# A change to a kernel

A Trainium2 kernel in Tile. Each change is traced through the code before it is run; then its result is given, and at the end why.

## The inputs

From the reference program:

~~~python
D_MODEL = 2048
BATCH = 1
SEQ = 256
DEPTH = 1
D_MIX = D_MODEL
D_LRU = D_MIX // 2
D_SC = D_MIX - D_LRU
N_LRU_HEADS = 8
LRU_HEAD_DIM = D_LRU // N_LRU_HEADS
N_SC_HEADS = 8
LRU_CONV_WIDTH = 4
SC_CONV_WIDTH = 3
LRU_C = 8.0
D_FF = 5632
FFN_RESIDUAL_SCALE = 0.5
NORM_EPS = 1e-6
D_IN_PROJ = 2 * D_LRU + 3 * D_SC
kernel_name = "hawk_shortconv_macaron_hybrid"
_drawn_inputs = setup_inputs
def setup_inputs(seed: int = 0) -> dict:
    key = jax.random.key(seed)
    ks = jax.random.split(key, 32)
    f32 = jnp.float32
    def normal(k, shape, fan_in):
        return jax.random.normal(k, shape, f32) * (fan_in ** -0.5)
    def gain(k, shape):
        return 1.0 + 0.02 * jax.random.normal(k, shape, f32)
    def small(k, shape):
        return 0.01 * jax.random.normal(k, shape, f32)
    L = DEPTH
    a0 = jax.random.uniform(ks[13], (L, D_LRU), f32, 0.9, 0.999) ** (1.0 / LRU_C)
    lru_lambda = jnp.log(a0) - jnp.log1p(-a0)
    return {
        "x": jax.random.normal(ks[0], (BATCH, SEQ, D_MODEL), f32),
        "ffn1_norm": gain(ks[1], (L, D_MODEL)),
        "ffn1_w_gate": normal(ks[2], (L, D_MODEL, D_FF), D_MODEL),
        "ffn1_w_up": normal(ks[3], (L, D_MODEL, D_FF), D_MODEL),
        "ffn1_w_down": normal(ks[4], (L, D_FF, D_MODEL), D_FF),
        "mix_norm": gain(ks[5], (L, D_MODEL)),
        "w_in": normal(ks[6], (L, D_MODEL, D_IN_PROJ), D_MODEL),
        "lru_conv_w": normal(ks[7], (L, LRU_CONV_WIDTH, D_LRU), LRU_CONV_WIDTH),
        "lru_conv_b": small(ks[8], (L, D_LRU)),
        "lru_w_a": normal(ks[9], (L, N_LRU_HEADS, LRU_HEAD_DIM, LRU_HEAD_DIM), LRU_HEAD_DIM),
        "lru_b_a": small(ks[10], (L, N_LRU_HEADS, LRU_HEAD_DIM)),
        "lru_w_i": normal(ks[11], (L, N_LRU_HEADS, LRU_HEAD_DIM, LRU_HEAD_DIM), LRU_HEAD_DIM),
        "lru_b_i": small(ks[12], (L, N_LRU_HEADS, LRU_HEAD_DIM)),
        "lru_lambda": lru_lambda,
        "sc_conv_w": normal(ks[14], (L, SC_CONV_WIDTH, D_SC), SC_CONV_WIDTH),
        "lru_out_norm": gain(ks[15], (L, D_LRU)),
        "sc_out_norm": gain(ks[16], (L, D_SC)),
        "w_out": normal(ks[17], (L, D_MIX, D_MODEL), D_MIX),
        "ffn2_norm": gain(ks[18], (L, D_MODEL)),
        "ffn2_w_gate": normal(ks[19], (L, D_MODEL, D_FF), D_MODEL),
        "ffn2_w_up": normal(ks[20], (L, D_MODEL, D_FF), D_MODEL),
        "ffn2_w_down": normal(ks[21], (L, D_FF, D_MODEL), D_FF),
        "final_norm": gain(ks[22], (D_MODEL,)),
    }
def setup_inputs(seed=0):
    import zlib
    import numpy as np
    out = dict(_drawn_inputs(seed))
    spreads = {}
    factors = {'ffn1_norm': 4.861,
     'lru_b_a': 49.762,
     'lru_b_i': 30.866,
     'lru_out_norm': 109.378,
     'sc_out_norm': 110.947,
     'ffn2_norm': 27.404,
     'final_norm': 22.639}
    for name, (base, spread) in spreads.items():
        noise = np.random.default_rng([zlib.crc32(name.encode()), seed]).standard_normal(out[name].shape)
        drawn = base * np.exp(spread * noise) if base else spread * noise
        out[name] = __import__('jax').numpy.asarray(drawn.astype(out[name].dtype))
    for name, factor in factors.items():
        out[name] = (out[name] * factor).astype(out[name].dtype)
    return out
~~~

## The kernel

This version passes the check below.

~~~python
import math
from collections import deque
from contextlib import ExitStack
import concourse.bass as bass
import concourse.tile as tile
from concourse import mybir
from concourse._compat import with_exitstack
from concourse.masks import make_identity
F32 = mybir.dt.float32
F32R = mybir.dt.float32r
AF = mybir.ActivationFunctionType
ALU = mybir.AluOpType
AX = mybir.AxisListType
P = 128
D = 2048
S = 256
FF = 5632
NT = S // P
KD = D // P
KF = FF // P
CW = 512
NC_D = D // CW
UK = 4
NH = 8
EPS = 1e-6
SQRT_FLOOR = 2.0**-114
class Engine:
    pinned = False
    def __init__(self, tc, engine):
        self.tc, self.engine = tc, engine
    def __getattr__(self, name):
        def call(*args, **kwargs):
            ins = getattr(self.engine, name)(*args, **kwargs)
            return self.tc.keep_in_program_order(ins) if Engine.pinned else ins
        return call
@with_exitstack
def hybrid_block(ctx: ExitStack, tc: tile.TileContext, a: dict, out: bass.AP):
    nc = tc.nc
    Engine.pinned = False
    dve, act, pe = (Engine(tc, e) for e in (nc.vector, nc.scalar, nc.tensor))
    x = a["x"][0]
    out = out[0]
    pending = deque()
    owed = [0.0]
    def defer(cost, fn):
        pending.append((cost, fn))
    def flush():
        while pending:
            pending.popleft()[1]()
    def pump(budget):
        owed[0] = min(owed[0], 0.0) + budget
        while pending and owed[0] > 0:
            cost, fn = pending.popleft()
            fn()
            owed[0] -= cost
    const = ctx.enter_context(tc.tile_pool(name="const", bufs=1))
    raws = ctx.enter_context(tc.tile_pool(name="raws", bufs=3))
    splits = ctx.enter_context(tc.tile_pool(name="splits", bufs=2))
    bigs = ctx.enter_context(tc.tile_pool(name="bigs", bufs=10))
    work = ctx.enter_context(tc.tile_pool(name="work", bufs=2))
    psum = ctx.enter_context(tc.tile_pool(name="psum", bufs=8, space=bass.MemoryType.PSUM))
    def bank(name):
        return psum.tile([P, 512], F32, tag="ps", name=name)
    def f32(ap):
        return ap.bitcast(F32)
    xres = const.tile([P, NT, D], F32, name="xres")
    def load_x(c):
        cs = slice(c * CW, (c + 1) * CW)
        nc.sync.dma_start(xres[:, :, cs], x[:, cs].rearrange("(t p) d -> p t d", p=P))
    ident = const.tile([P, P], F32, name="ident")
    make_identity(nc, ident)
    ones = const.tile([P, P], F32, name="ones")
    dve.memset(ones, 1.0)
    vec = {}
    def load_vectors(group, name, engine):
        n = sum(g[2] for g in group)
        rows = const.tile([n, P], F32, name=f"rows_{name}")
        cols = const.tile([P, n], F32, name=f"cols_{name}")
        at = 0
        for key, ap, k in group:
            engine.dma_start(rows[at : at + k, :], ap.rearrange("(r p) -> r p", p=P))
            vec[key] = cols[:, at : at + k]
            at += k
        def turn():
            pv = bank(f"pv_{name}")
            pe.transpose(pv[:, :n], rows, ident[:n, :n])
            dve.tensor_copy(cols, pv[:, :n])
        return turn
    first_turn = load_vectors([("ffn1_norm", a["ffn1_norm"][0], 16)], "first", nc.sync)
    load_x(0)
    first_turn()
    turns = [
        load_vectors(
            [
                ("mix_norm", a["mix_norm"][0], 16),
                ("ffn2_norm", a["ffn2_norm"][0], 16),
                ("lru_lambda", a["lru_lambda"][0], 8),
                ("lru_conv_b", a["lru_conv_b"][0], 8),
                ("lru_b_a", a["lru_b_a"][0].rearrange("h d -> (h d)"), 8),
                ("lru_b_i", a["lru_b_i"][0].rearrange("h d -> (h d)"), 8),
                ("lru_out_norm", a["lru_out_norm"][0], 8),
                ("sc_out_norm", a["sc_out_norm"][0], 8),
            ],
            "many",
            nc.gpsimd,
        ),
        load_vectors(
            [
                ("lru_conv_w", a["lru_conv_w"][0].rearrange("k d -> (k d)"), 32),
                ("sc_conv_w", a["sc_conv_w"][0].rearrange("k d -> (k d)"), 24),
            ],
            "conv",
            nc.gpsimd,
        ),
    ]
    def big(name):
        return bigs.tile([P, UK, 2 * S], F32R, tag="big", name=name)
    extra = []
    turn_of = {"raw": 0, "split": 0, "hold": False}
    def load(src, name, pieces=((0, UK),), loaded=None, kept=False):
        if kept is None and extra and not turn_of["hold"]:
            turn_of["raw"] += 1
            kept = turn_of["raw"] % 5 > 2
        if kept:
            raw = extra[0].tile([P, UK, CW], F32, tag="kept", name=f"raw_{name}", bufs=2)
        else:
            raw = raws.tile([P, UK, CW], F32, tag="raw", name=f"raw_{name}")
        for i, e in pieces:
            nc.sync.dma_start(raw[:, i:e, :], src[i * P : e * P].rearrange("(j p) c -> p j c", p=P))
            if loaded:
                loaded(i)
        return raw
    def parts_of(raw, name, pieces=((0, 2), (2, UK)), split=None):
        pool, bufs = splits, 2
        if extra:
            turn_of["split"] += 1
            if turn_of["split"] % 3 == 0:
                pool, bufs = extra[0], 1
        hi = pool.tile([P, UK, CW], F32R, tag="hi", name=f"hi_{name}", bufs=bufs)
        lo = pool.tile([P, UK, CW], F32R, tag="lo", name=f"lo_{name}", bufs=bufs)
        for i, e in pieces:
            if split:
                split(i)
            act.copy(hi[:, i:e, :], raw[:, i:e, :])
            if split:
                dve.tensor_tensor(lo[:, i:e, :], raw[:, i:e, :], f32(hi[:, i:e, :]), op=ALU.subtract)
        if not split:
            dve.tensor_tensor(lo, raw, f32(hi), op=ALU.subtract)
        return [(hi[:, j, :], lo[:, j, :]) for j in range(UK)]
    def unit(src, name):
        return parts_of(load(src, name, kept=None), name)
    def stationary(tile, t):
        return [(tile[:, j, t * P : (t + 1) * P], tile[:, j, S + t * P : S + (t + 1) * P]) for j in range(UK)]
    def multiply(targets, blk, apart=False):
        more = dict(skip_group_check=True) if apart else {}
        for ps, st, begin, _ in targets:
            for j in range(UK):
                pe.matmul(ps, st[j][0], blk[j][0], start=begin and j == 0, stop=False, **more)
                pe.matmul(ps, st[j][1], blk[j][0], start=False, stop=False, **more)
        for ps, st, _, end in targets:
            for j in range(UK):
                pe.matmul(ps, st[j][0], blk[j][1], start=False, stop=end and j == UK - 1, **more)
    class Norm:
        def __init__(self, name, gain):
            self.name, self.gain = name, gain
            self.xT = [None] * (KD // UK)
            self.ss = work.tile([P, NT, NC_D], F32, tag="ss", name=f"ss_{name}")
        def squares(self, c):
            for t in range(NT):
                junk = work.tile([P, CW], F32, tag="junk", name=f"junk_{self.name}_{c}_{t}", bufs=1)
                act.activation(
                    junk, xres[:, t, c * CW : (c + 1) * CW], AF.Square, accum_out=self.ss[:, t, c : c + 1]
                )
        def turn(self, ks):
            for k in ks:
                pt = bank(f"pt_{self.name}_{k}")[:, :S]
                for t in range(NT):
                    pe.transpose(pt[:, t * P : (t + 1) * P], xres[:, t, k * P : (k + 1) * P], ident)
                g = self.gain[:, k : k + 1]
                if k % UK == 0:
                    self.xT[k // UK] = big(f"xT_{self.name}_{k // UK}")
                xT = self.xT[k // UK][:, k % UK, :]
                hi, lo = xT[:, :S], xT[:, S:]
                act.activation(hi, pt, AF.Copy, scale=g)
                dve.scalar_tensor_tensor(lo, pt, g, f32(hi), op0=ALU.mult, op1=ALU.subtract)
        def later(self, c):
            defer(1.6, lambda: self.turn(range(4 * c, 4 * c + 4)))
            defer(0.1, lambda: self.squares(c))
        def factor(self):
            tot = work.tile([P, NT], F32, tag="tot", name=f"tot_{self.name}")
            dve.reduce_sum(tot, self.ss, axis=AX.X)
            self.r = inv_sqrt(tot, D, self.name)
        def rows(self):
            pb = bank(f"pb_{self.name}")
            for t in range(NT):
                dg = work.tile([P, P], F32, tag="diag", name=f"diag_{self.name}_{t}", bufs=1)
                dve.tensor_scalar(dg, ident, self.r[:, t : t + 1], None, op0=ALU.mult)
                pe.matmul(pb[:, t * P : (t + 1) * P], ones, dg, start=True, stop=True)
            self.bc = work.tile([P, S], F32, tag="bc", name=f"bc_{self.name}")
            dve.tensor_copy(self.bc, pb[:, :S])
    def inv_sqrt(tot, n, name, w=NT):
        def t(tag):
            return work.tile([P, w], F32, tag=f"{tag}{w}", name=f"{tag}_{name}")
        v, s, y, q, r = (t(tag) for tag in "vsyqr")
        dve.tensor_scalar(v, tot, 1.0 / n, EPS, op0=ALU.mult, op1=ALU.add)
        act.activation(s, v, AF.Sqrt)
        dve.reciprocal(y, s)
        dve.tensor_tensor(q, y, y, op=ALU.mult)
        dve.tensor_tensor(q, q, v, op=ALU.mult)
        dve.tensor_scalar(q, q, -0.5, 1.5, op0=ALU.mult, op1=ALU.add)
        dve.tensor_tensor(r, y, q, op=ALU.mult)
        return r
    def columns(w, c0, xT, name):
        ps = [bank(f"ps_{name}_{f}") for f in range(4)]
        for u in range(KD // UK):
            blk = unit(w[u * UK * P : (u + 1) * UK * P, c0 : c0 + CW], f"{name}_{u}")
            for j in range(UK):
                hi, lo = blk[j]
                x = xT[u][:, j, :]
                for f in range(4):
                    fs = slice(f * P, (f + 1) * P)
                    begin, end = u == 0 and j == 0, u == KD // UK - 1 and j == UK - 1
                    pe.matmul(ps[f], hi[:, fs], x, start=begin, stop=False)
                    pe.matmul(ps[f][:, :S], lo[:, fs], x[:, :S], start=False, stop=end)
            pump(1.5)
        return ps
    def product(w, c, us, y, name, stagger=False, between=None):
        ps = [bank(f"ps_{name}_{t}") for t in range(NT)]
        cs = slice(c * CW, (c + 1) * CW)
        late = []
        for i, u in enumerate(us):
            blk = unit(w[u * UK * P : (u + 1) * UK * P, cs], f"{name}_{u}")
            begin, end = i == 0, i == len(us) - 1
            if stagger and i >= len(us) - 2:
                late.append((u, blk, begin, end))
            else:
                multiply([(ps[t], stationary(y(u), t), begin, end) for t in range(NT)], blk)
            if between:
                between(i)
            pump(1.5)
        for t in range(NT):
            for u, blk, begin, end in late:
                multiply([(ps[t], stationary(y(u), t), begin, end)], blk)
        return ps
    def seven_of(x0, x1, v, spare, parts):
        a11, a12, a21, a22 = v[0, 0], v[0, 1], v[1, 0], v[1, 1]
        dve.tensor_tensor(spare, a21, a22, op=ALU.add)
        dve.tensor_tensor(a21, a11, a21, op=ALU.subtract)
        dve.tensor_tensor(a11, spare, a11, op=ALU.subtract)
        dve.tensor_tensor(a12, a12, a11, op=ALU.subtract)
        sf = {0: stationary(x0, 0), 1: stationary(x1, 0), 3: stationary(x1, 1)}
        for (i, q), (hi, lo) in zip(((4, spare), (5, a11), (6, a21), (2, a12)), parts):
            act.copy(hi, q)
            dve.tensor_tensor(lo, q, f32(hi), op=ALU.subtract)
            sf[i] = [(hi[:, j, :], lo[:, j, :]) for j in range(UK)]
        return sf
    def quad(tile):
        return tile.rearrange("p (j c) -> p j c", j=UK)
    def seven(w, rows, c0, sf, xs, name, keep, between=None):
        a, c, e, d = (bank(f"ps_{name}_{n}") for n in "aced")
        def get(u, n, kept=False):
            src = w[u * UK * P : (u + 1) * UK * P, c0 + n * CW : c0 + (n + 1) * CW]
            return load(src, f"{name}_{u}{n}", kept=kept)
        (r0, r1), two = rows, len(xs) > 1
        w11, w12 = get(r0, 0, True), get(r0, 1, True)
        b2, w22 = get(xs[0][0], 1), get(r1, 1)
        b3 = get(xs[1][0], 1) if two else None
        a2, w21 = get(xs[0][0], 0), get(r1, 0)
        a3 = get(xs[1][0], 0) if two else None
        def snap(ps, n):
            s = keep(f"{n}_{name}")
            act.copy(s, ps)
            return s
        def product_of(i, raw, ps, begin=False, end=True):
            multiply([(ps, sf[i], begin, end)], parts_of(raw, f"{name}_p{i}"), True)
        def usual(i, raw, n, *targets):
            blk = parts_of(raw, f"{name}_x{i}{n}")
            multiply([(ps, stationary(xs[i][1], t), b, z) for ps, t, b, z in targets], blk, True)
        product_of(0, w11, a, True)
        s1 = snap(a, "s1")
        dve.tensor_tensor(w11, w12, w11, op=ALU.subtract)
        product_of(4, w11, c, True)
        s5 = snap(c, "s5")
        usual(0, b2, 1, (e, 1, True, not two), (c, 0, False, False))
        dve.tensor_tensor(w11, w22, w11, op=ALU.subtract)
        product_of(5, w11, a)
        u2 = snap(a, "u2")
        if between:
            between()
        if two:
            usual(1, b3, 1, (e, 1, False, True), (c, 0, False, False))
        dve.tensor_tensor(w12, w22, w12, op=ALU.subtract)
        product_of(6, w12, a)
        u3 = snap(a, "u3")
        product_of(2, w22, c)
        usual(0, a2, 0, (d, 0, True, False), (a, 1, False, False))
        dve.tensor_tensor(w11, w21, w11, op=ALU.subtract)
        product_of(3, w11, a, end=not two)
        if two:
            usual(1, a3, 0, (a, 1, False, True), (d, 0, False, False))
        product_of(1, w21, d)
        dve.tensor_tensor(u3, u3, s5, op=ALU.add)
        dve.tensor_tensor(u3, e, u3, op=ALU.add)
        dve.tensor_tensor(u2, c, u2, op=ALU.add)
        dve.tensor_tensor(s1, d, s1, op=ALU.add)
        return {(1, 1): u3, (0, 1): u2, (1, 0): a, (0, 0): s1}
    def ffn(tag, norm, after, opening=None):
        with tc.tile_pool(name=f"ffn{tag}", bufs=1) as fp:
            extra.append(fp)
            turn_of["hold"] = True
            wg, wu, wd = (a[f"ffn{tag}_w_{s}"][0] for s in ("gate", "up", "down"))
            def keep(name, dt=F32):
                return fp.tile([P, CW], dt, tag="keep", name=name, bufs=13)
            hidden = {}
            turned = {}
            waiting = []
            def turn_hidden(u, t, h, again):
                if u not in hidden:
                    hidden[u] = big(f"h{tag}_{u}")
                pt = bank(f"ph{tag}_{u}_{t}")
                for j in range(UK):
                    pe.transpose(pt[:, j * P : (j + 1) * P], h[:, j * P : (j + 1) * P], ident)
                pt = pt.rearrange("p (j c) -> p j c", j=UK)
                hi = hidden[u][:, :, t * P : (t + 1) * P]
                lo = hidden[u][:, :, S + t * P : S + (t + 1) * P]
                act.copy(hi, pt)
                dve.tensor_tensor(lo, pt, f32(hi), op=ALU.subtract)
                if again:
                    act.copy(quad(h), pt)
                    turned[u, t] = quad(h)
            def settle():
                while waiting:
                    turn_hidden(*waiting.pop(0))
            if opening:
                Engine.pinned = True
                pg = opening(wg)
                Engine.pinned = False
                flush()
            else:
                pg = product(wg, 0, range(4), norm.xT.__getitem__, f"g{tag}_0")
                flush()
            norm.factor()
            norm.rows()
            sg = [keep(f"sg{tag}_0_{t}") for t in range(NT)]
            for t in range(NT):
                act.activation(sg[t], pg[t], AF.Silu, scale=norm.r[:, t : t + 1])
            vs = [fp.tile([P, UK, 2, S], F32, tag="kept", name=f"v{tag}_{i}", bufs=2) for i in range(2)]
            vs = [vs[u // 2][:, :, u % 2, :] for u in range(4)]
            bcs = norm.bc.unsqueeze(1).to_broadcast([P, UK, S])
            xs = []
            for u in range(4):
                x = f32(norm.xT[u])
                dve.tensor_tensor(vs[u], x[:, :, :S], x[:, :, S:], op=ALU.add)
                dve.tensor_tensor(vs[u], vs[u], bcs, op=ALU.mult)
                xs.append(big(f"x{tag}_{u}"))
                act.copy(xs[u][:, :, :S], vs[u])
                dve.tensor_tensor(xs[u][:, :, S:], vs[u], f32(xs[u][:, :, :S]), op=ALU.subtract)
                if u == 1:
                    pair = [big(f"xs{tag}_{i}") for i in range(2)]
                    sf = seven_of(
                        xs[0], xs[1], {(t, i): vs[i][:, :, t * P : (t + 1) * P] for t in range(NT) for i in range(2)},
                        quad(keep(f"spare{tag}")),
                        [(b[:, :, o : o + P], b[:, :, o + P : o + S]) for b in pair for o in (0, S)],
                    )
            xs = list(enumerate(xs))[2:]
            pu = product(wu, 0, range(4), norm.xT.__getitem__, f"u{tag}_0")
            for t in range(NT):
                dve.scalar_tensor_tensor(sg[t], pu[t], norm.r[:, t : t + 1], sg[t], op0=ALU.mult, op1=ALU.mult)
                waiting.append((0, t, sg[t], False))
            turn_of["hold"] = False
            if tag == 1:
                prepare()
            def down(last):
                us = sorted(set(hidden) | {w[0] for w in waiting})
                def update(c, t, ps):
                    xr = xres[:, t, c * CW : (c + 1) * CW]
                    Engine.pinned = last and tag == 2 and c == NC_D - 1
                    dve.scalar_tensor_tensor(xr, ps, 0.5, xr, op0=ALU.mult, op1=ALU.add)
                    if last:
                        after(c, t)
                for c in (0, 3):
                    end = last and tag == 2 and c == NC_D - 1
                    ps = product(
                        wd, c, us, hidden.get, f"d{tag}_{us[0]}_{c}", end, (lambda i: settle()) if c == 0 else None
                    )
                    for t in range(NT):
                        update(c, t, ps[t])
                    if c == 0:
                        m, n = us[-2:]
                        sh = seven_of(
                            hidden[m], hidden[n], {(t, i): turned[u, t] for t in range(NT) for i, u in ((0, m), (1, n))},
                            quad(keep(f"hspare{tag}_{m}")),
                            [[quad(keep(f"hs{tag}_{m}_{i}_{z}", F32R)) for z in range(2)] for i in range(4)],
                        )
                        q = seven(wd, (m, n), CW, sh, [(u, hidden[u]) for u in us[:-2]], f"d{tag}_{m}", keep)
                        for c1 in (1, 2):
                            for t in range(NT):
                                update(c1, t, q[t, c1 - 1])
                hidden.clear()
                turned.clear()
            for s in range(5):
                c0 = CW + 2 * s * CW
                g = seven(wg, (0, 1), c0, sf, xs, f"g{tag}_{s}", keep, settle)
                for q in ((1, 1), (0, 1), (1, 0), (0, 0)):
                    if q == (1, 0):
                        z = keep(f"z{tag}_{s}")
                        act.activation(z, g[q], AF.Silu)
                        g[q] = z
                    else:
                        act.activation(g[q], g[q], AF.Silu)
                h = seven(wu, (0, 1), c0, sf, xs, f"u{tag}_{s}", keep)
                for t, n in ((1, 1), (0, 1), (1, 0), (0, 0)):
                    dve.tensor_tensor(g[t, n], h[t, n], g[t, n], op=ALU.mult)
                    waiting.append((1 + 2 * s + n, t, g[t, n], s % 2 == 0))
                if s % 2 == 0:
                    down(s == 4)
            extra.clear()
    def small(name):
        return const.tile([P, NH], F32, name=name)
    sp2, hba, hbi = small("sp2"), small("hba"), small("hbi")
    def prepare():
        for t in turns:
            t()
        lam = vec["lru_lambda"]
        m, e, den, sr, s2, pl = (small(f"lam_{n}") for n in ("abs", "exp", "den", "s", "s2", "poly"))
        act.activation(m, lam, AF.Abs)
        act.activation(e, m, AF.Exp, scale=-1.0)
        dve.tensor_scalar(den, e, 2.0, None, op0=ALU.add)
        dve.reciprocal(den, den)
        dve.tensor_tensor(sr, e, den, op=ALU.mult)
        dve.tensor_tensor(s2, sr, sr, op=ALU.mult)
        dve.tensor_scalar(pl, s2, 2.0 / 17, 2.0 / 15, op0=ALU.mult, op1=ALU.add)
        for d in (13, 11, 9, 7, 5, 3, 1):
            dve.tensor_tensor(pl, pl, s2, op=ALU.mult)
            dve.tensor_scalar(pl, pl, 2.0 / d, None, op0=ALU.add)
        dve.tensor_tensor(pl, pl, sr, op=ALU.mult)
        dve.tensor_scalar(sp2, lam, -1.0, 0.0, op0=ALU.mult, op1=ALU.max)
        dve.tensor_tensor(sp2, sp2, pl, op=ALU.add)
        dve.tensor_scalar(sp2, sp2, 2.0, None, op0=ALU.mult)
        dve.tensor_scalar(hba, vec["lru_b_a"], 0.5, None, op0=ALU.mult)
        dve.tensor_scalar(hbi, vec["lru_b_i"], 0.5, None, op0=ALU.mult)
    n1 = Norm("n1", vec["ffn1_norm"])
    def opening(wg):
        ps = [bank(f"ps_g1_0_{t}") for t in range(NT)]
        for u in range(KD // UK):
            src = wg[u * UK * P : (u + 1) * UK * P, :CW]
            if u == 0:
                pieces = ((0, 1), (1, 2), (2, 4))
                raw = load(src, "g1_0_0", pieces, lambda i: load_x(1) if i == 1 else None)
                blk = parts_of(raw, "g1_0_0", pieces, lambda i: n1.turn((i,) if i < 2 else (2, 3)))
            else:
                blk = unit(src, f"g1_0_{u}")
            for j in range(UK):
                begin, end = u == 0 and j == 0, u == KD // UK - 1 and j == UK - 1
                for t in range(NT):
                    yh, yl = stationary(n1.xT[u], t)[j]
                    pe.matmul(ps[t], yh, blk[j][0], start=begin, stop=False)
                    pe.matmul(ps[t], yl, blk[j][0], start=False, stop=False)
                    pe.matmul(ps[t], yh, blk[j][1], start=False, stop=end)
                if j == (u > 0) and u + 1 < NC_D:
                    if u:
                        load_x(u + 1)
                        n1.squares(u - 1)
                    n1.turn(range(4 * u + 4, 4 * u + 8))
                elif j == 2 and u + 1 == NC_D:
                    n1.squares(u - 1)
                    n1.squares(u)
        return ps
    held = {}
    def to_mixer(c, t):
        if t == 0:
            if c == 0:
                held["nm"] = Norm("nm", vec["mix_norm"])
        else:
            held["nm"].later(c)
    ffn(1, n1, to_mixer, opening)
    nm = held["nm"]
    with tc.tile_pool(name="mixer", bufs=1) as mp, tc.tile_pool(name="mixw", bufs=2) as mw:
        wgate = {}
        def gate_weights(key, src):
            raw = raws.tile([P, NH, P], F32, tag="raw", name=f"rawgate_{key}")
            nc.sync.dma_start(raw, src.rearrange("h i j -> i h j"))
            both = bigs.tile([P, 2, NH, P], F32R, tag="big", name=f"gate_{key}")
            hi, lo = both[:, 0], both[:, 1]
            act.copy(hi, raw)
            dve.tensor_tensor(lo, raw, f32(hi), op=ALU.subtract)
            wgate[key] = (hi, lo)
        yT = []
        acc = mp.tile([P, 2, S], F32, name="acc")
        bc2 = mp.tile([P, S], F32, name="bc2")
        w_in = a["w_in"][0]
        cw, scw = vec["lru_conv_w"], vec["sc_conv_w"]
        zx, gv, hs, vs, ds, ts, cc, ys, xcs = ({} for _ in range(9))
        def tmp(tag, name, w=S, dt=F32, bufs=2):
            return mw.tile([P, w], dt, tag=tag, name=f"{tag}_{name}", bufs=bufs)
        def halves(ps, name):
            b = tmp("half", name, bufs=4)
            act.copy(b, ps[:, S:])
            return b
        def conv_lru(q):
            z = zx.pop(q)
            xc = tmp("xc", q, bufs=3)
            act.activation(
                xc, z[:, :S], AF.Identity, scale=cw[:, q : q + 1], bias=vec["lru_conv_b"][:, q : q + 1]
            )
            for kk in range(1, 4):
                w1 = cw[:, 8 * kk + q : 8 * kk + q + 1]
                dve.scalar_tensor_tensor(xc, z[:, kk : kk + S], w1, xc, op0=ALU.mult, op1=ALU.add)
            xcs[q] = xc
        def gates(q):
            xc = xcs.pop(q)
            xs = tmp("xs", q, 2 * S, F32R)
            act.copy(xs[:, :S], xc)
            dve.tensor_tensor(xs[:, S:], xc, f32(xs[:, :S]), op=ALU.subtract)
            th = {}
            for g, hb in (("a", hba), ("i", hbi)):
                hi, lo = wgate[g]
                pg = bank(f"pgate_{g}_{q}")
                pe.matmul(pg[:, :S], hi[:, q, :], xs[:, :S], start=True, stop=False)
                pe.matmul(pg[:, :S], hi[:, q, :], xs[:, S:], start=False, stop=False)
                pe.matmul(pg[:, :S], lo[:, q, :], xs[:, :S], start=False, stop=True)
                th[g] = tmp(f"th{g}", q, bufs=1)
                act.activation(th[g], pg[:, :S], AF.Tanh, bias=hb[:, q : q + 1], scale=0.5)
            T = hs[q]
            sp = sp2[:, q : q + 1]
            act.activation(T, th["a"], AF.Tanh, bias=sp, scale=sp)
            v = vs[q // 4][:, (q % 4) * S : (q % 4 + 1) * S]
            dve.scalar_tensor_tensor(v, th["i"], 1.0, xc, op0=ALU.add, op1=ALU.mult)
        def roots(half):
            T = ts[half]
            d = tmp("d", half, 4 * S, bufs=1)
            dve.tensor_scalar(d, T, 1.0, None, op0=ALU.add)
            dve.tensor_scalar(T, T, SQRT_FLOOR, None, op0=ALU.max)
            act.activation(T, T, AF.Sqrt)
            ds[half] = d
        def inverse(q):
            d = ds[q // 4][:, (q % 4) * S : (q % 4 + 1) * S]
            dve.reciprocal(d, d)
        def drive(half):
            T, v, d = ts[half], vs[half], ds[half]
            dve.tensor_tensor(v, v, d, op=ALU.mult)
            dve.tensor_tensor(v, v, T, op=ALU.mult)
            dve.tensor_scalar(d, d, 2.0, -1.0, op0=ALU.mult, op1=ALU.add)
        def scan(q):
            o = slice((q % 4) * S, (q % 4 + 1) * S)
            d, v = ds[q // 4][:, o], vs[q // 4][:, o]
            dve.tensor_tensor_scan(hs[q], d, v, 0.0, op0=ALU.mult, op1=ALU.add)
        def finish(y, k, gain, grp, first):
            sq = tmp("ysq", k)
            act.activation(sq, y, AF.Square)
            ac = acc[:, grp, :]
            if first:
                dve.tensor_copy(ac, sq)
            else:
                dve.tensor_tensor(ac, ac, sq, op=ALU.add)
            hi, lo = yT[k // UK][:, k % UK, :S], yT[k // UK][:, k % UK, S:]
            act.activation(hi, y, AF.Copy, scale=gain)
            dve.scalar_tensor_tensor(lo, y, gain, f32(hi), op0=ALU.mult, op1=ALU.subtract)
        def gelu(q):
            g = gv.pop(q)
            g2 = tmp("g2", q)
            act.activation(g2, g, AF.Square)
            act.activation(g2, g2, AF.Copy, scale=0.044715, bias=1.0)
            dve.tensor_tensor(g2, g2, g, op=ALU.mult)
            act.activation(g2, g2, AF.Tanh, scale=math.sqrt(2.0 / math.pi))
            dve.scalar_tensor_tensor(g2, g2, 1.0, g, op0=ALU.add, op1=ALU.mult)
            dve.scalar_tensor_tensor(g2, g2, 0.5, hs.pop(q), op0=ALU.mult, op1=ALU.mult)
            finish(g2, q, vec["lru_out_norm"][:, q : q + 1], 0, q == 0)
        def conv_short(q):
            z = cc.pop(q)
            dve.tensor_tensor(z[:, 2:], z[:, 2:], bc2, op=ALU.mult)
            y = tmp("y", q, bufs=8)
            act.activation(y, z[:, :S], AF.Copy, scale=scw[:, q : q + 1])
            for kk in range(1, 3):
                w1 = scw[:, 8 * kk + q : 8 * kk + q + 1]
                dve.scalar_tensor_tensor(y, z[:, kk : kk + S], w1, y, op0=ALU.mult, op1=ALU.add)
            dve.tensor_tensor(y, y, bc, op=ALU.mult)
            ys[q] = y
        def lru_x(ps, half):
            qs = range(4 * half, 4 * half + 4)
            for f, q in enumerate(qs):
                z = tmp("zx", q, S + 3, bufs=4)
                nc.gpsimd.memset(z[:, :3], 0.0)
                b = halves(ps[f], f"x{q}")
                dve.tensor_tensor(b, ps[f][:, :S], b, op=ALU.add)
                dve.tensor_tensor(z[:, 3:], b, bc, op=ALU.mult)
                zx[q] = z
            ts[half] = tmp("T", half, 4 * S)
            vs[half] = tmp("v", half, 4 * S, bufs=1)
            for q in qs:
                hs[q] = ts[half][:, (q % 4) * S : (q % 4 + 1) * S]
                defer(1.2, lambda q=q: conv_lru(q))
                defer(0.8, lambda q=q: gates(q))
            defer(1.2, lambda: roots(half))
            for q in qs:
                defer(1.7, lambda q=q: inverse(q))
            defer(2.8, lambda: drive(half))
            for q in qs:
                defer(0.6, lambda q=q: scan(q))
        def lru_gate(ps, half):
            for f in range(4):
                q = 4 * half + f
                g = tmp("g", q, bufs=4)
                b = halves(ps[f], f"g{q}")
                dve.tensor_tensor(g, ps[f][:, :S], b, op=ALU.add)
                dve.tensor_tensor(g, g, bc, op=ALU.mult)
                gv[q] = g
                defer(1.9, lambda q=q: gelu(q))
        def sc_c(ps, half):
            for f in range(4):
                q = 4 * half + f
                c = tmp("cc", q, S + 2, bufs=5)
                nc.gpsimd.memset(c[:, :2], 0.0)
                act.copy(c[:, 2:], ps[f][:, S:])
                dve.tensor_tensor(c[:, 2:], ps[f][:, :S], c[:, 2:], op=ALU.add)
                cc[q] = c
        def sc_x(ps, half):
            for f in range(4):
                q = 4 * half + f
                c = cc[q][:, 2:]
                b = halves(ps[f], f"sx{q}")
                dve.tensor_tensor(b, ps[f][:, :S], b, op=ALU.add)
                dve.tensor_tensor(c, b, c, op=ALU.mult)
                defer(1.5, lambda q=q: conv_short(q))
        def sc_b(ps, half):
            if any(4 * half + f not in ys for f in range(4)):
                flush()
            for f in range(4):
                q = 4 * half + f
                y = ys.pop(q)
                b = halves(ps[f], f"b{q}")
                dve.tensor_tensor(b, ps[f][:, :S], b, op=ALU.add)
                dve.tensor_tensor(y, b, y, op=ALU.mult)
                defer(0.8, lambda q=q, y=y: finish(y, NH + q, vec["sc_out_norm"][:, q : q + 1], 1, q == 0))
        order = [
            (lru_x, 0, 0), (lru_x, 0, 1), (sc_c, 3, 0), (lru_gate, 1, 0), (sc_x, 4, 0),
            (lru_gate, 1, 1), (sc_c, 3, 1), (sc_x, 4, 1), (sc_b, 2, 0), (sc_b, 2, 1),
        ]
        for i, (use, part, half) in enumerate(order):
            ps = columns(w_in, part * (D // 2) + half * CW, nm.xT, f"in_{part}_{half}")
            if i == 0:
                flush()
                nm.factor()
                nm.rows()
                bc = nm.bc
                dve.tensor_tensor(bc2, bc, bc, op=ALU.mult)
                gate_weights("a", a["lru_w_a"][0])
                gate_weights("i", a["lru_w_i"][0])
                yT += [big(f"yT_{u}") for u in range(KD // UK)]
            use(ps, half)
        n2 = Norm("n2", vec["ffn2_norm"])
        w_out = a["w_out"][0]
        rs = []
        for c in range(NC_D):
            cs = slice(c * CW, (c + 1) * CW)
            for g in range(2):
                if c == 0 and g == 1:
                    flush()
                ps = product(w_out, c, (2 * g, 2 * g + 1), yT.__getitem__, f"o{c}_{g}")
                if c == 0:
                    pst = bank(f"pst_{g}")
                    for t in range(NT):
                        pe.matmul(
                            pst[:, t : t + 1], acc[:, g, t * P : (t + 1) * P], ones[:, :1], start=True, stop=True
                        )
                    tot = work.tile([P, NT], F32, tag="tot", name=f"tot_y{g}")
                    dve.tensor_copy(tot, pst[:, :NT])
                    rs.append(inv_sqrt(tot, D // 2, f"y{g}"))
                for t in range(NT):
                    xr = xres[:, t, cs]
                    dve.scalar_tensor_tensor(xr, ps[t], rs[g][:, t : t + 1], xr, op0=ALU.mult, op1=ALU.add)
            n2.later(c)
    fss = const.tile([P, NT, NC_D], F32, name="fss")
    ov = out.rearrange("(t p) d -> p t d", p=P)
    def last(c, t):
        if c == 0 and t == 0:
            held["fin"] = bigs.tile([P, D], F32, tag="big", name="fin")
            nc.scalar.dma_start(held["fin"], a["final_norm"].partition_broadcast(P))
        fin = held["fin"]
        cs = slice(c * CW, (c + 1) * CW)
        xr = xres[:, t, cs]
        part = fss[:, t, c : c + 1]
        junk = work.tile([P, CW], F32, tag="junk", name=f"junk_f_{c}_{t}", bufs=1)
        act.activation(junk, xr, AF.Square, accum_out=part)
        def single(tag):
            return work.tile([P, 1], F32, tag=tag, name=f"{tag}_{t}")
        if c < NC_D - 1:
            dve.scalar_tensor_tensor(xr, xr, -0.5, fin[:, cs], op0=ALU.mult, op1=ALU.mult)
            if c == NC_D - 2:
                pre = held[t] = single("pre")
                dve.reduce_sum(pre, fss[:, t, : c + 1], axis=AX.X)
                dve.tensor_scalar(pre, pre, 1.0 / D, EPS, op0=ALU.mult, op1=ALU.add)
                if t == 0:
                    lastgain = fin[:, D - CW :]
                    dve.tensor_scalar(lastgain, lastgain, -0.5, None, op0=ALU.mult)
                act.activation(single("root"), pre, AF.Sqrt)
            return
        v, y, q, r = (single(f"f{n}") for n in "vyqr")
        act.activation(y, part, AF.Sqrt, bias=held[t], scale=1.0 / D)
        dve.reciprocal(y, y)
        dve.scalar_tensor_tensor(v, part, 1.0 / D, held[t], op0=ALU.mult, op1=ALU.add)
        dve.scalar_tensor_tensor(q, v, y, y, op0=ALU.mult, op1=ALU.mult)
        dve.scalar_tensor_tensor(r, q, -3.0, y, op0=ALU.add, op1=ALU.mult)
        for engine, begin, end in ((act, 0, 256), (dve, 1536, 2048), (act, 256, 768), (dve, 768, 1536)):
            o = slice(begin, end)
            xo = xres[:, t, o]
            if begin == D - CW:
                dve.scalar_tensor_tensor(xo, xo, r, fin[:, o], op0=ALU.mult, op1=ALU.mult)
            elif engine is act:
                act.activation(xo, xo, AF.Copy, scale=r)
            else:
                dve.tensor_scalar(xo, xo, r, None, op0=ALU.mult)
            nc.sync.dma_start(ov[:, t, o], xo)
    ffn(2, n2, last)
_INS = [
    "x", "ffn1_norm", "ffn1_w_gate", "ffn1_w_up", "ffn1_w_down", "mix_norm", "w_in",
    "lru_conv_w", "lru_conv_b", "lru_w_a", "lru_b_a", "lru_w_i", "lru_b_i", "lru_lambda",
    "sc_conv_w", "lru_out_norm", "sc_out_norm", "w_out",
    "ffn2_norm", "ffn2_w_gate", "ffn2_w_up", "ffn2_w_down", "final_norm",
]
def kernel(**inputs):
    import numpy as _np
    import concourse.bacc as _bacc
    import concourse.tile as _tile
    from concourse import mybir as _mybir
    from concourse.bass_utils import run_bass_kernel_spmd as _run
    nc = _bacc.Bacc("TRN2", target_bir_lowering=False, num_devices=1, dynamic_dma_scratch_size=2048)
    arrays, args = {}, {}
    for name in _INS:
        v = _np.ascontiguousarray(inputs[name])
        arrays[f"in_{name}_dram"] = v
        args[name] = nc.dram_tensor(
            f"in_{name}_dram", v.shape, _mybir.dt.from_np(v.dtype), kind="ExternalInput"
        ).ap()
    o = nc.dram_tensor("out_0_dram", (1, S, D), F32, kind="ExternalOutput").ap()
    with _tile.TileContext(nc) as tc:
        hybrid_block(tc, args, o)
    r = _run(nc, [arrays], core_ids=[0])
    return r.results[0]["out_0_dram"]
~~~

## The check

Each version is built for the chip and then run in the instruction-level simulator with its race detector on. The run must end, and the outputs must be finite and agree with the reference within bounds. A version can fail by a data race, a semaphore race, a deadlock, NaN or inf, wrong values, a read of memory that it has not written, or a refusal by the build. The simulator fills memory that was never written with NaN and refuses most reads of bytes that still belong to an earlier tile. Tile gives a tile its slot at its first write; tiles of one tag take their slots in the order in which the code first writes them, while other ready work may be reordered; a deadlock over slots is found when the kernel is built. The race detector takes semaphore waits and drains, with what follows from them, as order. Queue order serves between TensorE's matmuls and transposes, except in the row-tile case below; on another engine it does not order a compute instruction's write after an earlier compute instruction's read, whatever the distance. It also counts as data races, when nothing orders them, two engines on one PSUM bank and 32-partition quadrant, reads included; two matmuls from different row tiles of one tiling mode into one bank and quadrant; and two Pool instructions in which different Q7 cores both read or both write the same 16 partitions, the cores being counted from each operand's start partition. A wait on an engine's compute instruction covers its earlier compute instructions. Most reads of SBUF or PSUM bytes last written under another tensor's name are refused, padding included.

## Change 1, to the kernel above

~~~diff
--- before.py
+++ after.py
@@ -256,7 +256,7 @@
         return sf
     def quad(tile):
         return tile.rearrange("p (j c) -> p j c", j=UK)
-    def seven(w, rows, c0, sf, xs, name, keep, between=None):
+    def seven(w, rows, c0, sf, xs, name, keep, done, between=None):
         a, c, e, d = (bank(f"ps_{name}_{n}") for n in "aced")
         def get(u, n, kept=False):
             src = w[u * UK * P : (u + 1) * UK * P, c0 + n * CW : c0 + (n + 1) * CW]
@@ -282,29 +282,28 @@
         product_of(4, w11, c, True)
         s5 = snap(c, "s5")
         usual(0, b2, 1, (e, 1, True, not two), (c, 0, False, False))
+        if between:
+            between()
         dve.tensor_tensor(w11, w22, w11, op=ALU.subtract)
         product_of(5, w11, a)
         u2 = snap(a, "u2")
-        if between:
-            between()
         if two:
             usual(1, b3, 1, (e, 1, False, True), (c, 0, False, False))
         dve.tensor_tensor(w12, w22, w12, op=ALU.subtract)
         product_of(6, w12, a)
         u3 = snap(a, "u3")
+        done(1, 1, e, [u3, s5])
         product_of(2, w22, c)
+        done(0, 1, c, [u2])
         usual(0, a2, 0, (d, 0, True, False), (a, 1, False, False))
         dve.tensor_tensor(w11, w21, w11, op=ALU.subtract)
         product_of(3, w11, a, end=not two)
         if two:
             usual(1, a3, 0, (a, 1, False, True), (d, 0, False, False))
+        done(1, 0, a, [])
         product_of(1, w21, d)
-        dve.tensor_tensor(u3, u3, s5, op=ALU.add)
-        dve.tensor_tensor(u3, e, u3, op=ALU.add)
-        dve.tensor_tensor(u2, c, u2, op=ALU.add)
-        dve.tensor_tensor(s1, d, s1, op=ALU.add)
-        return {(1, 1): u3, (0, 1): u2, (1, 0): a, (0, 0): s1}
-    def ffn(tag, norm, after, opening=None):
+        done(0, 0, d, [s1])
+    def ffn(tag, norm, after, opening=False):
         with tc.tile_pool(name=f"ffn{tag}", bufs=1) as fp:
             extra.append(fp)
             turn_of["hold"] = True
@@ -331,24 +330,11 @@
             def settle():
                 while waiting:
                     turn_hidden(*waiting.pop(0))
-            if opening:
-                Engine.pinned = True
-                pg = opening(wg)
-                Engine.pinned = False
-                flush()
-            else:
-                pg = product(wg, 0, range(4), norm.xT.__getitem__, f"g{tag}_0")
-                flush()
-            norm.factor()
-            norm.rows()
-            sg = [keep(f"sg{tag}_0_{t}") for t in range(NT)]
-            for t in range(NT):
-                act.activation(sg[t], pg[t], AF.Silu, scale=norm.r[:, t : t + 1])
             vs = [fp.tile([P, UK, 2, S], F32, tag="kept", name=f"v{tag}_{i}", bufs=2) for i in range(2)]
             vs = [vs[u // 2][:, :, u % 2, :] for u in range(4)]
-            bcs = norm.bc.unsqueeze(1).to_broadcast([P, UK, S])
-            xs = []
-            for u in range(4):
+            xs, sf = [], {}
+            def normalise(u):
+                bcs = norm.bc.unsqueeze(1).to_broadcast([P, UK, S])
                 x = f32(norm.xT[u])
                 dve.tensor_tensor(vs[u], x[:, :, :S], x[:, :, S:], op=ALU.add)
                 dve.tensor_tensor(vs[u], vs[u], bcs, op=ALU.mult)
@@ -357,61 +343,119 @@
                 dve.tensor_tensor(xs[u][:, :, S:], vs[u], f32(xs[u][:, :, :S]), op=ALU.subtract)
                 if u == 1:
                     pair = [big(f"xs{tag}_{i}") for i in range(2)]
-                    sf = seven_of(
-                        xs[0], xs[1], {(t, i): vs[i][:, :, t * P : (t + 1) * P] for t in range(NT) for i in range(2)},
-                        quad(keep(f"spare{tag}")),
-                        [(b[:, :, o : o + P], b[:, :, o + P : o + S]) for b in pair for o in (0, S)],
+                    sf.update(
+                        seven_of(
+                            xs[0], xs[1],
+                            {(t, i): vs[i][:, :, t * P : (t + 1) * P] for t in range(NT) for i in range(2)},
+                            quad(keep(f"spare{tag}")),
+                            [(b[:, :, o : o + P], b[:, :, o + P : o + S]) for b in pair for o in (0, S)],
+                        )
                     )
+            ps = {(m, t): bank(f"ps_{m}{tag}_0_{t}") for m in "gu" for t in range(NT)}
+            Engine.pinned = opening
+            for u in range(KD // UK):
+                for m, w in (("g", wg), ("u", wu)):
+                    n = f"{m}{tag}_0_{u}"
+                    src = w[u * UK * P : (u + 1) * UK * P, :CW]
+                    if opening and (u, m) == (0, "g"):
+                        pieces = ((0, 1), (1, 2), (2, 4))
+                        raw = load(src, n, pieces, lambda i: load_x(1) if i == 1 else None)
+                        blk = parts_of(raw, n, pieces, lambda i: norm.turn((i,) if i < 2 else (2, 3)))
+                        for j in range(UK):
+                            for t in range(NT):
+                                yh, yl = stationary(norm.xT[u], t)[j]
+                                pe.matmul(ps[m, t], yh, blk[j][0], start=j == 0, stop=False)
+                                pe.matmul(ps[m, t], yl, blk[j][0], start=False, stop=False)
+                                pe.matmul(ps[m, t], yh, blk[j][1], start=False, stop=False)
+                        continue
+                    raw = load(src, n)
+                    if opening and u < 2 and m == "u":
+                        load_x(u + 2)
+                    blk = parts_of(raw, n, ((0, 2), (2, 4)), (lambda i: None) if opening else None)
+                    if opening and u < 3 and m == "u":
+                        norm.turn(range(4 * u + 4, 4 * u + 8))
+                        if u == 0:
+                            norm.squares(0)
+                        norm.squares(u + 1)
+                    multiply([(ps[m, t], stationary(norm.xT[u], t), u == 0, u == 3) for t in range(NT)], blk)
+                    pump(1.5)
+                    if (u, m) == (1, "u"):
+                        Engine.pinned = False
+                        flush()
+                    elif (u, m) == (2, "u") and opening or (u, m) == (2, "g") and not opening:
+                        norm.factor()
+                    elif (u, m) == (3, "g") and opening or (u, m) == (2, "u"):
+                        norm.rows()
+                        normalise(0)
+                    if u == 3:
+                        for k in range(len(xs), len(xs) + 2):
+                            if k < 4:
+                                normalise(k)
+            for k in range(len(xs), 4):
+                normalise(k)
             xs = list(enumerate(xs))[2:]
-            pu = product(wu, 0, range(4), norm.xT.__getitem__, f"u{tag}_0")
             for t in range(NT):
-                dve.scalar_tensor_tensor(sg[t], pu[t], norm.r[:, t : t + 1], sg[t], op0=ALU.mult, op1=ALU.mult)
-                waiting.append((0, t, sg[t], False))
+                sg = keep(f"sg{tag}_0_{t}")
+                act.activation(sg, ps["g", t], AF.Silu, scale=norm.r[:, t : t + 1])
+                dve.scalar_tensor_tensor(sg, ps["u", t], norm.r[:, t : t + 1], sg, op0=ALU.mult, op1=ALU.mult)
+                waiting.append((0, t, sg, False))
             turn_of["hold"] = False
             if tag == 1:
                 prepare()
             def down(last):
                 us = sorted(set(hidden) | {w[0] for w in waiting})
-                def update(c, t, ps):
+                m, n = us[-2:]
+                def update(c, t, *parts):
                     xr = xres[:, t, c * CW : (c + 1) * CW]
-                    Engine.pinned = last and tag == 2 and c == NC_D - 1
-                    dve.scalar_tensor_tensor(xr, ps, 0.5, xr, op0=ALU.mult, op1=ALU.add)
+                    for p in parts:
+                        dve.scalar_tensor_tensor(xr, p, 0.5, xr, op0=ALU.mult, op1=ALU.add)
                     if last:
                         after(c, t)
                 for c in (0, 3):
                     end = last and tag == 2 and c == NC_D - 1
                     ps = product(
-                        wd, c, us, hidden.get, f"d{tag}_{us[0]}_{c}", end, (lambda i: settle()) if c == 0 else None
+                        wd, c, us[:-2] + [n, m], hidden.get, f"d{tag}_{m}_{c}", end,
+                        (lambda i: settle()) if c == 0 else None,
                     )
+                    Engine.pinned = end
                     for t in range(NT):
                         update(c, t, ps[t])
                     if c == 0:
-                        m, n = us[-2:]
                         sh = seven_of(
                             hidden[m], hidden[n], {(t, i): turned[u, t] for t in range(NT) for i, u in ((0, m), (1, n))},
                             quad(keep(f"hspare{tag}_{m}")),
                             [[quad(keep(f"hs{tag}_{m}_{i}_{z}", F32R)) for z in range(2)] for i in range(4)],
                         )
-                        q = seven(wd, (m, n), CW, sh, [(u, hidden[u]) for u in us[:-2]], f"d{tag}_{m}", keep)
-                        for c1 in (1, 2):
-                            for t in range(NT):
-                                update(c1, t, q[t, c1 - 1])
+                        got = {}
+                        def add(t, b, ps, tiles):
+                            got[t, b] = [ps] + tiles
+                            if (0, b) in got and (1, b) in got:
+                                for i in range(NT):
+                                    update(1 + b, i, *got[i, b])
+                        seven(wd, (m, n), CW, sh, [(u, hidden[u]) for u in us[:-2]], f"d{tag}_{m}", keep, add)
                 hidden.clear()
                 turned.clear()
             for s in range(5):
                 c0 = CW + 2 * s * CW
-                g = seven(wg, (0, 1), c0, sf, xs, f"g{tag}_{s}", keep, settle)
-                for q in ((1, 1), (0, 1), (1, 0), (0, 0)):
-                    if q == (1, 0):
-                        z = keep(f"z{tag}_{s}")
-                        act.activation(z, g[q], AF.Silu)
-                        g[q] = z
-                    else:
-                        act.activation(g[q], g[q], AF.Silu)
-                h = seven(wu, (0, 1), c0, sf, xs, f"u{tag}_{s}", keep)
-                for t, n in ((1, 1), (0, 1), (1, 0), (0, 0)):
-                    dve.tensor_tensor(g[t, n], h[t, n], g[t, n], op=ALU.mult)
-                    waiting.append((1 + 2 * s + n, t, g[t, n], s % 2 == 0))
+                sg = {}
+                def total(ps, tiles):
+                    for p in tiles[1:]:
+                        dve.tensor_tensor(tiles[0], tiles[0], p, op=ALU.add)
+                    if not tiles:
+                        return ps
+                    dve.tensor_tensor(tiles[0], ps, tiles[0], op=ALU.add)
+                    return tiles[0]
+                def gate(t, n, ps, tiles):
+                    g = total(ps, tiles)
+                    sg[t, n] = tiles[0] if tiles else keep(f"z{tag}_{s}")
+                    act.activation(sg[t, n], g, AF.Silu)
+                def up(t, n, ps, tiles):
+                    dve.tensor_tensor(sg[t, n], total(ps, tiles), sg[t, n], op=ALU.mult)
+                    if (t, n) == (1, 0):
+                        settle()
+                    waiting.append((1 + 2 * s + n, t, sg[t, n], s % 2 == 0))
+                seven(wg, (0, 1), c0, sf, xs, f"g{tag}_{s}", keep, gate, settle)
+                seven(wu, (0, 1), c0, sf, xs, f"u{tag}_{s}", keep, up)
                 if s % 2 == 0:
                     down(s == 4)
             extra.clear()
@@ -440,32 +484,6 @@
         dve.tensor_scalar(hba, vec["lru_b_a"], 0.5, None, op0=ALU.mult)
         dve.tensor_scalar(hbi, vec["lru_b_i"], 0.5, None, op0=ALU.mult)
     n1 = Norm("n1", vec["ffn1_norm"])
-    def opening(wg):
-        ps = [bank(f"ps_g1_0_{t}") for t in range(NT)]
-        for u in range(KD // UK):
-            src = wg[u * UK * P : (u + 1) * UK * P, :CW]
-            if u == 0:
-                pieces = ((0, 1), (1, 2), (2, 4))
-                raw = load(src, "g1_0_0", pieces, lambda i: load_x(1) if i == 1 else None)
-                blk = parts_of(raw, "g1_0_0", pieces, lambda i: n1.turn((i,) if i < 2 else (2, 3)))
-            else:
-                blk = unit(src, f"g1_0_{u}")
-            for j in range(UK):
-                begin, end = u == 0 and j == 0, u == KD // UK - 1 and j == UK - 1
-                for t in range(NT):
-                    yh, yl = stationary(n1.xT[u], t)[j]
-                    pe.matmul(ps[t], yh, blk[j][0], start=begin, stop=False)
-                    pe.matmul(ps[t], yl, blk[j][0], start=False, stop=False)
-                    pe.matmul(ps[t], yh, blk[j][1], start=False, stop=end)
-                if j == (u > 0) and u + 1 < NC_D:
-                    if u:
-                        load_x(u + 1)
-                        n1.squares(u - 1)
-                    n1.turn(range(4 * u + 4, 4 * u + 8))
-                elif j == 2 and u + 1 == NC_D:
-                    n1.squares(u - 1)
-                    n1.squares(u)
-        return ps
     held = {}
     def to_mixer(c, t):
         if t == 0:
@@ -473,7 +491,7 @@
                 held["nm"] = Norm("nm", vec["mix_norm"])
         else:
             held["nm"].later(c)
-    ffn(1, n1, to_mixer, opening)
+    ffn(1, n1, to_mixer, True)
     nm = held["nm"]
     with tc.tile_pool(name="mixer", bufs=1) as mp, tc.tile_pool(name="mixw", bufs=2) as mw:
         wgate = {}
~~~

### Trace

**Step 1. Hunks in order.**
- `seven`: gains `done`; `between` moves ahead of `product_of(5, …)`; the closing sums and the returned dict become four `done` calls. Touches banks a, c, e, d and "keep" tiles.
- `ffn`: the gate and up products of columns 0..511 are merged into one loop over `ps[m, t]` (four banks). `normalise(u)` becomes a function, and `factor` and `rows` move inside the loop. Tags: "raw", "hi"/"lo", "kept", "big", "keep".
- `down`: unit order becomes `us[:-2] + [n, m]`; `update` takes several parts; columns 1 and 2 are updated from `add`, called by `seven`.
- s loop: `total`, `gate` and `up` consume results; `settle()` is also called inside `up`.
- The module-level `opening` goes; `ffn(1, n1, to_mixer, True)`.

**Step 2. Opening loads and turns.** Is each x chunk loaded and turned before use? `load_x(1)` goes out in piece i = 1. At (0,"u") comes `load_x(2)`, then `turn(4..7)`, which reads chunk 1. At (1,"u") come `load_x(3)` and `turn(8..11)` on chunk 2. At (2,"u") comes `turn(12..15)` on chunk 3. xT[u] therefore exists before `multiply` at u = 1, 2, 3. Squares: 0 and 1 at u = 0, 2 at u = 1, 3 at u = 2. `factor()` follows (2,"u"), so all of `ss` is written. Closed.

**Step 3. The factor/rows chain.** With opening: (2,"u") takes the `factor` branch, and (3,"g") does `rows` and `normalise(0)`. Then `range(1, 3)` gives normalise 1 and 2, and at (3,"u") `range(3, 5)` gives 3. Without opening: `flush` at (1,"u"), `factor` at (2,"g"), `rows` and `normalise(0)` at (2,"u"), the rest at u = 3. `norm.bc` and `norm.r` come before their readers. In ffn2 only `n2.later(3)` can still be pending at entry, and the pump at (0,"g") turns xT[3] long before u = 3.

**Step 4. PSUM accumulation.** Each (m, t) owns one bank. `start` is set only at u = 0, j = 0; `stop` falls at u = 3. The special (0,"g") path skips `multiply` and stops nothing. Four accumulation banks leave four of eight for the pt and pb tiles, each evacuated directly. No bank holds two open groups.

**Step 5. "big" slots (10).** xT takes 4, x_0 and x_1 two, the pair two, x_2 and x_3 two: ten. xT frees after the u = 3 matmuls and `normalise`, none of which needs a later "big" tile. Six stay for `sf` and `xs`, leaving four for hidden. First writes run h0, h2, h1, h4, h3, …; the groups have 3, 4 and 4 units, and a group's successors wait on an earlier `down`. It fits.

**Step 6. "keep" slots (13).** In `down` there are four turned tiles, hspare and eight hs tiles: 13. The up tiles are last read by the `up` products earlier in the code. During `seven`, eight hs and four snaps make 12. It fits. `vs` takes both "kept" slots; its last readers precede w11 of s = 0.

**Step 7. Unit order in `down`.** For s = 0: the gate's `settle` turns unit 0, and `up` at (1,0) settles (2,1) and (2,0). Waiting then holds unit 1, so us = [0, 1, 2], m = 1, n = 2, order [0, 2, 1]. `between(0)` settles unit 1 before it is used. For s = 2: us = [3, 4, 5, 6], order 3, 4, 6, 5, with 5 settled after i = 0. For s = 4 the pattern repeats with 7, 8, 10, 9. Turned entries for m and n exist before `seven_of`.

**Step 8. The arithmetic of `done`.** Are the banks final when `done` reads them? e ends with `usual(1, b3…)`, c with `product_of(2)`, a with `usual(1, a3…)` or `product_of(3)`, d with `product_of(1)`. Each call follows its bank's last matmul. `total` gives u3 + s5 + e, the old sum. `up` on (1,0) has one PSUM input, which the Trainium skill's PSUM page allows for VectorE. Values agree.

**Step 9. The order of `update`.** `add` fires per column once both t are present. The calls are `done(1, 1, …)`, `done(0, 1, …)`, `done(1, 0, …)`, `done(0, 0, …)`. After the second call b = 1 is complete, so `update(1 + b, …)` runs c = 2 for t = 0 and 1. Only after the fourth does b = 0 give c = 1. The column sequence is therefore 0, 2, 1, 3, where the removed `for c1 in (1, 2)` gave 0, 1, 2, 3. Does any `after` depend on that?

**Step 10. `to_mixer`.** `later(2)` comes before `later(1)`. `Norm.turn` sets xT[2] before xT[1], harmless. The c = 3 product's four pumps bring 6.0 against 5.1 deferred for columns 0, 2 and 1, so these are turned before `columns` reads them; column 3 is turned by the pump at u = 0 there. No fault in ffn1.

**Step 11. `last`, in ffn2 with s = 4.** `last(0, t)` writes `fss[:, t, 0:1]` through `accum_out=part`. Next comes `last(2, 0)`: it writes `fss[:, 0, 2:3]`, then meets `if c == NC_D - 2`, with NC_D = 4, so c = 2 matches. It issues `dve.reduce_sum(pre, fss[:, t, : c + 1], axis=AX.X)` over columns 0, 1 and 2. Who wrote `fss[:, 0, 1]`? Its only writer is the activation in `last(1, 0)`, which is called after the fourth `done`, later in the code. `fss` is a `const` tile with no memset. Tile derives the write after this read as a WAR dependence, so on every schedule the reduce reads an unwritten column. The same holds for t = 1.

**Step 12. Consequence.** The unwritten column holds the simulator's NaN fill. `pre` would become NaN, then pass through `held[t]` as the bias of the Sqrt and through r into every output column. The first event is the read itself; NaN follows from it.

**Step 13. Weighing.** Slots, banks, the normalise chain and the partial sums close. The column order 0, 2, 1, 3 breaks the partial sum in `last`, with certainty on every schedule. The forecast is a read of never-written memory at the `reduce_sum` of `fss`; the close alternative is that the same read is reported as NaN.

Verdict before the run: it reads memory that it has not written, or goes out of bounds (chance of passing: 3 in 100).

### Result

The version read memory that it had not written, or went out of bounds.

~~~text
RuntimeError: Attempt to read data for sbuf tensor fss_8011 (id: 974) accessed memory that's partially uninitialized
~~~

## Trying a fix

Step 11 found it: the uninitialized sbuf tensor `fss_8011` is `fss`, read by `reduce_sum` in `last` under `c == NC_D - 2`. The repair must take the sum at the third column finished, now c = 1, over three columns, keeping the early update of column 2.

~~~diff
--- before.py
+++ after.py
@@ -705,7 +705,7 @@
         if c < NC_D - 1:
             dve.scalar_tensor_tensor(xr, xr, -0.5, fin[:, cs], op0=ALU.mult, op1=ALU.mult)
-            if c == NC_D - 2:
+            if c == 1:
                 pre = held[t] = single("pre")
-                dve.reduce_sum(pre, fss[:, t, : c + 1], axis=AX.X)
+                dve.reduce_sum(pre, fss[:, t, : NC_D - 1], axis=AX.X)
                 dve.tensor_scalar(pre, pre, 1.0 / D, EPS, op0=ALU.mult, op1=ALU.add)
                 if t == 0:
~~~

With columns finished as 0, 2, 1, 3, `last(1, t)` comes when columns 0 and 2 of `fss` for that t are written and its own activation has just written column 1. `held[t]` is set for both t before c = 3, and the last gain is still scaled once. No tile or slot is added. The build already passed; the remaining risk is a race or wrong values that the first fault hid, which the trace makes unlikely. Chance of passing: 91 in 100.

The patched version passed the check.

The pass confirms that the read of `fss` was the only failure left for the check; the patched version was not run on a chip. The patch cures the fault: all three columns are written before the sum, and column 2 is still updated early. It ties `last` to the order 0, 2, 1, 3 by the literal 1. The sum could instead be taken at the start of the c = 3 path, whatever the order before it.

## Why change 1 failed

The deciding rule comes from the code: a partial sum needs every column it reads to be written earlier in code order, since Tile orders a later write after the read and cannot supply its data. Before the change, `for c1 in (1, 2)` protected the same `reduce_sum`. By the code a chip would also go wrong (not run): `pre` takes whatever column 1 held and omits that column's squares.

The trace in hindsight. Step 11 decided it, prepared by step 9's order, and the cause is right.

Step 8 is false in part: "e ends with `usual(1, b3…)`". In the `down` of s = 0, us = [0, 1, 2], so `xs` has one entry and `two` is false; e then ends with `usual(0, b2, 1, (e, 1, True, not two), …)`. `done(1, 1, …)` still follows it, so the step's conclusion stands. Step 1 calls `opening` module-level; it was defined inside `hybrid_block`, and nothing later rests on that.

The failing run bears out step 12: the read is reported before any NaN. The patched version's pass leaves no failure from slots, banks or the `normalise` chain in the simulator.

To carry over. When results are consumed as soon as each is ready instead of in a fixed loop, write down the new call order and check every callback that reads a running range, such as `fss[:, t, : c + 1]`, for entries now produced later.
